# A change to a kernel

A Trainium2 kernel in Tile. Each change is traced through the code before it is run; then its result is given, and at the end why.

## The inputs

From the reference program:

~~~python
D_MODEL = 1024
BATCH = 1
SEQ = 1024
DEPTH = 1
CHUNK = 64
Q_BLOCK = 128
D_MIX = D_MODEL
DIFF_HEADS = 4
DIFF_QK_DIM = 64
DIFF_V_DIM = 2 * DIFF_QK_DIM
DIFF_WIDTH = DIFF_HEADS * DIFF_V_DIM
MLA_HEADS = 4
MLA_Q_RANK = 256
MLA_KV_RANK = 128
MLA_NOPE_DIM = 128
MLA_ROPE_DIM = 64
MLA_QK_DIM = MLA_NOPE_DIM + MLA_ROPE_DIM
MLA_V_DIM = 128
MLA_WIDTH = MLA_HEADS * MLA_V_DIM
ROPE_THETA = 10000.0
REL_BUCKETS = 32
REL_MAX_DIST = 128
RMS_EPS = 1e-6
NEG_INF = -1e30
COL_DIFF_Q = DIFF_HEADS * 2 * DIFF_QK_DIM
COL_DIFF_K = DIFF_HEADS * 2 * DIFF_QK_DIM
COL_DIFF_V = DIFF_WIDTH
COL_MLA_CQ = MLA_Q_RANK
COL_MLA_CKV = MLA_KV_RANK
COL_MLA_KR = MLA_ROPE_DIM
COL_GATE = D_MIX
IN_COLS = COL_DIFF_Q + COL_DIFF_K + COL_DIFF_V + COL_MLA_CQ + COL_MLA_CKV + COL_MLA_KR + COL_GATE
kernel_name = "hybrid_diffattn_mla_parallel_heads"
_drawn_inputs = setup_inputs
def setup_inputs(seed: int = 0) -> dict:
    key = jax.random.key(seed)
    ks = jax.random.split(key, 24)
    f32 = jnp.float32
    nrm = lambda k, shape, s: jax.random.normal(k, shape, f32) * s
    gain = lambda k, shape: 1.0 + 0.1 * jax.random.normal(k, shape, f32)
    x = jax.random.normal(ks[0], (BATCH, SEQ, D_MODEL), f32)
    c = jax.random.normal(ks[1], (BATCH, D_MODEL), f32)
    offset = jax.random.randint(ks[2], (BATCH, 1), 0, 1024, dtype=jnp.int32) * CHUNK
    positions = (offset + jnp.arange(SEQ, dtype=jnp.int32)[None, :]).astype(jnp.int32)
    return {
        "x": x,
        "c": c,
        "positions": positions,
        "rel_bias": nrm(ks[3], (REL_BUCKETS, DIFF_HEADS), 0.5),
        "ada_w": nrm(ks[4], (DEPTH, D_MODEL, 3 * D_MODEL), 0.5 * D_MODEL ** -0.5),
        "ada_b": nrm(ks[5], (DEPTH, 3 * D_MODEL), 0.02),
        "norm_g": gain(ks[6], (DEPTH, D_MODEL)),
        "w_in": nrm(ks[7], (DEPTH, D_MODEL, IN_COLS), D_MODEL ** -0.5),
        "diff_q_norm": gain(ks[8], (DEPTH, DIFF_QK_DIM)),
        "diff_k_norm": gain(ks[9], (DEPTH, DIFF_QK_DIM)),
        "diff_lambda": nrm(ks[10], (DEPTH, 4, DIFF_QK_DIM), 0.1),
        "diff_sub_norm": gain(ks[11], (DEPTH, DIFF_V_DIM)),
        "mla_q_a_norm": gain(ks[12], (DEPTH, MLA_Q_RANK)),
        "mla_kv_a_norm": gain(ks[13], (DEPTH, MLA_KV_RANK)),
        "w_uq": nrm(ks[14], (DEPTH, MLA_Q_RANK, MLA_HEADS * MLA_QK_DIM), MLA_Q_RANK ** -0.5),
        "w_uk": nrm(ks[15], (DEPTH, MLA_KV_RANK, MLA_HEADS * MLA_NOPE_DIM), MLA_KV_RANK ** -0.5),
        "w_uv": nrm(ks[16], (DEPTH, MLA_KV_RANK, MLA_HEADS * MLA_V_DIM), MLA_KV_RANK ** -0.5),
        "mla_q_norm": gain(ks[17], (DEPTH, MLA_QK_DIM)),
        "mla_k_norm": gain(ks[18], (DEPTH, MLA_QK_DIM)),
        "w_out": nrm(ks[19], (DEPTH, D_MIX, D_MODEL), D_MIX ** -0.5),
    }
def setup_inputs(seed=0):
    import zlib
    import numpy as np
    out = dict(_drawn_inputs(seed))
    spreads = {}
    factors = {'rel_bias': 3.541,
     'ada_b': 5.018,
     'norm_g': 4.028,
     'diff_q_norm': 8.0,
     'diff_k_norm': 8.0,
     'diff_lambda': 8.0,
     'diff_sub_norm': 4.566,
     'mla_q_a_norm': 8.0,
     'mla_kv_a_norm': 8.0,
     'w_uq': 4.119,
     'w_uk': 4.461,
     'mla_q_norm': 8.0,
     'mla_k_norm': 8.0}
    for name, (base, spread) in spreads.items():
        noise = np.random.default_rng([zlib.crc32(name.encode()), seed]).standard_normal(out[name].shape)
        drawn = base * np.exp(spread * noise) if base else spread * noise
        out[name] = __import__('jax').numpy.asarray(drawn.astype(out[name].dtype))
    for name, factor in factors.items():
        out[name] = (out[name] * factor).astype(out[name].dtype)
    return out
~~~

## The kernel

This version passes the check below. Parts that the changes do not touch are left out, as marked.

~~~python
import math
from contextlib import ExitStack
import concourse.bass as bass
import concourse.tile as tile
from concourse import mybir
from concourse.masks import make_identity
F32 = mybir.dt.float32
F32R = mybir.dt.float32r
I32 = mybir.dt.int32
AF = mybir.ActivationFunctionType
ALU = mybir.AluOpType
AX = mybir.AxisListType
PSUM = bass.MemoryType.PSUM
DRAM = bass.MemoryType.DRAM
P = 128
S = 1024
D = 1024
NT = S // P
KT = D // P
EPS = 1e-6
BIG = 1e30
MAGIC = 12582912.0
THRESH = (1, 2, 3, 4, 5, 6, 7, 8, 12, 16, 23, 32, 46, 64, 91)
LAM_INIT = 0.8 - 0.6 * math.exp(-0.3 * 0)
CQ, CKV, KR = 256, 128, 64
COL_DQ, COL_DK, COL_DV, COL_MLA, COL_G = 0, 512, 1024, 1536, 1984
INV_2PI_LIMBS = 6
W1 = 7
BANKS = {"a": 4, "b": 3, "t": 1}
class Fused:
    def __init__(self, ctx, tc, ins, out, general, tagname, flag=None):
        self.flag = flag
        self.ctx, self.tc, self.nc = ctx, tc, tc.nc
        self.i, self.out = ins, out
        self.general = general
        self.pre = tagname
    def pool(self, ctx, name, bufs=1, **kw):
        return ctx.enter_context(self.tc.tile_pool(name=self.pre + name, bufs=bufs, **kw))
    def mm3(self, out, wh, wl, xh, xl, start, stop):
        t = self.nc.tensor
        t.matmul(out, wh, xh, start=start, stop=False)
        t.matmul(out, wh, xl, start=False, stop=False)
        t.matmul(out, wl, xh, start=False, stop=stop)
    def rstd(self, out, ss, scale, pool):
        a, v = self.nc.scalar.activation, self.nc.vector
        n = out.shape[1]
        x = pool.tile([P, 8], F32, name="rsx", tag="rsv", bufs=4)[:, :n]
        t = pool.tile([P, 8], F32, name="rst", tag="rstt", bufs=4)[:, :n]
        v.tensor_scalar(x, ss, scale, EPS, op0=ALU.mult, op1=ALU.add)
        a(t, x, AF.Ln)
        a(t, t, AF.Exp, scale=-0.5)
        v.scalar_tensor_tensor(x, x, -0.5, t, op0=ALU.mult, op1=ALU.mult)
        v.tensor_tensor(x, x, t, op=ALU.mult)
        v.scalar_tensor_tensor(out, x, 1.5, t, op0=ALU.add, op1=ALU.mult)
    def act_tables(self):
        self.tc.keep_in_program_order(self.nc.scalar.preload_act_table_set("natural_log_exp_and_others"))
    def constants(self):
        nc, i = self.nc, self.i
        c = self.c = self.pool(self.ctx, "const")
        self.eps_t = c.tile([P, 1], F32, name="eps_t")
        nc.vector.memset(self.eps_t, EPS)
        self.ones = c.tile([P, P], F32, name="ones")
        nc.vector.memset(self.ones, 1.0)
        self.ident = c.tile([P, P], F32, name="ident")
        make_identity(nc, self.ident)
        self.ident_r = c.tile([P, P], F32R, name="ident_r")
        nc.vector.tensor_copy(self.ident_r, self.ident)
        d = nc.gpsimd.dma_start
        self.c_col = c.tile([P, KT], F32, name="c_col")
        nc.sync.dma_start(self.c_col, i["c"].rearrange("o (k p) -> p (o k)", p=P))
        self.ng = c.tile([P, KT], F32, name="ng")
        d(self.ng, i["norm_g"].rearrange("o (k p) -> p (o k)", p=P))
        self.adab = c.tile([P, 16], F32, name="adab")
        d(self.adab, i["ada_b"][0:1, 0:2048].rearrange("o (k p) -> p (o k)", p=P))
    def constants_late(self, c, tp):
        nc, i = self.nc, self.i
        v = nc.vector
        d = nc.sync.dma_start
        self.mqa = c.tile([P, 2], F32, name="mqa")
        self.mkva = c.tile([P, 1], F32, name="mkva")
        self.gsub = c.tile([P, 1], F32, name="gsub")
        self.gd = c.tile([P, 64], F32, name="gd")
        self.gm = c.tile([P, 64], F32, name="gm")
        self.gmc = c.tile([P, 1], F32, name="gmc")
        self.nlam = c.tile([P, 1], F32, name="nlam")
        raw = tp("craw")
        gd, gm, gmc, dl = raw[:, 0:64], raw[:, 64:128], raw[:, 128:129], raw[:, 256:512]
        col = lambda x: x.rearrange("o (k p) -> p (o k)", p=P)
        d(self.mkva, col(i["mla_kv_a_norm"]))
        d(self.mqa, col(i["mla_q_a_norm"]))
        d(self.gd, i["diff_q_norm"].to_broadcast([P, 64]))
        d(gd, i["diff_k_norm"].to_broadcast([P, 64]))
        d(self.gm, i["mla_q_norm"][:, P:].to_broadcast([P, 64]))
        d(gm, i["mla_k_norm"][:, P:].to_broadcast([P, 64]))
        d(self.gmc, col(i["mla_q_norm"][:, 0:P]))
        d(gmc, col(i["mla_k_norm"][:, 0:P]))
        d(self.gsub, col(i["diff_sub_norm"]))
        d(dl, i["diff_lambda"].rearrange("o f n -> o (f n)").to_broadcast([P, 256]))
        yield
        for g, other, n in ((self.gd, gd, 64), (self.gm, gm, 192), (self.gmc, gmc, 192)):
            v.scalar_tensor_tensor(g, g, -(float(n) ** -0.5), other, op0=ALU.mult, op1=ALU.mult)
        v.tensor_scalar(self.gsub, self.gsub, 1.0 - LAM_INIT, None, op0=ALU.mult)
        dl = dl.rearrange("p (a b n) -> p a b n", a=2, b=2)
        pr = raw[:, 512:640].rearrange("p (a n) -> p a n", a=2)
        ls = raw[:, 640:642]
        v.tensor_tensor(pr, dl[:, :, 0, :], dl[:, :, 1, :], op=ALU.mult)
        v.tensor_reduce(ls, pr, axis=AX.X, op=ALU.add)
        nc.scalar.activation(ls, ls, AF.Exp)
        v.tensor_tensor(self.nlam, ls[:, 1:2], ls[:, 0:1], op=ALU.subtract)
        v.tensor_scalar(self.nlam, self.nlam, -LAM_INIT, None, op0=ALU.add)
    def rope_tables(self, c, tp):
        nc, i = self.nc, self.i
        v = nc.vector
        self.cc = c.tile([P, NT, 64], F32, name="cc")
        self.sc = c.tile([P, NT, 64], F32, name="sc")
# ... lines 116 to 121 left out
        quarters = [q for n in range(3 if self.general else 2) for t in [tp(f"rope{n}")] for q in range(0, D, 256) for q in [t[:, q : q + 256]]]
        buf = lambda nm: quarters.pop().rearrange("p (t n) -> p t n", t=NT)
        ang = buf("ang")
        v.tensor_tensor(
# ... lines 126 to 130 left out
        def reduce_turns(t):
            v.tensor_scalar(n, t, MAGIC, None, op0=ALU.add)
            v.tensor_scalar(n, n, -MAGIC, None, op0=ALU.add)
            v.tensor_tensor(t, t, n, op=ALU.subtract)
# ... lines 135 to 173 left out
        hpi = c.tile([P, 1], F32, name="hpi")
        v.memset(hpi, math.pi / 2)
        sh = buf("sh")
        ch = buf("ch")
        nc.scalar.activation(sh, ang, AF.Sin, scale=0.5)
        nc.scalar.activation(ch, ab, AF.Sin, scale=-0.5, bias=hpi)
        s2 = n
        v.tensor_tensor(s2, sh, sh, op=ALU.mult)
        for h in range(2):
            v.tensor_scalar(self.cc[:, :, h * 32 : h * 32 + 32], s2, -2.0, 1.0, op0=ALU.mult, op1=ALU.add)
            stt(self.sc[:, :, h * 32 : h * 32 + 32], sh, -2.0 if h == 0 else 2.0, ch, op0=ALU.mult, op1=ALU.mult)
    def prologue(self):
        nc, i, c = self.nc, self.i, self.c
# ... lines 187 to 191 left out
        self.dk_d, self.dq_d = (spill.tile([8, P, S], F32, name=f"d{n}_d") for n in "kq")
        self.mkp_d, self.mqp_d = (spill.tile([4, P, S], F32, name=f"mp{n}_d") for n in "kq")
        self.mk_d, self.mq_d = (spill.tile([4, P, S], F32, name=f"m{n}_d") for n in "kq")
        self.dv_d, self.mv_d = (spill.tile([4, P, NT, P], F32, name=f"{n}v_d") for n in "dm")
        hp = self.pool(self.hctx, "h")
        xp = self.pool(xctx, "x", side="right")
        self.hTh = hp.tile([P, KT, S], F32R, name="hTh")
        xT = [[hp.tile([P, 512], F32, name="xTk", tag="hl", bufs=2 * KT) for _ in range(KT)] for _ in range(2)]
        self.hTl = [[], []]
        self.wctx = ExitStack()
        self.wp = self.pool(self.wctx, "w")
        self.act_tables()
        sc = self.silu_c = c.tile([P, KT], F32, name="silu_c")
        e = c.tile([P, KT], F32, name="e_c")
        a.activation(e, self.c_col, AF.Exp, scale=-1.0)
        v.tensor_scalar(e, e, 1.0, None, op0=ALU.add)
        v.reciprocal(e, e)
        v.tensor_tensor(sc, e, self.c_col, op=ALU.mult)
        ada = i["ada_w"][0].rearrange("(k p) n -> p k n", p=P)[:, :, 0 : 2 * D].rearrange("p k (h n) -> p k h n", h=2)
        x = i["x"][0].rearrange("(t p) n -> p t n", p=P)
        xs, adas = [], []
        unit = [], [], 448
        def load_x(s):
            xt = xp.tile([P, D], F32, name="xt", tag="xt", bufs=NT)
            nc.sync.dma_start(xt, x[:, s, :])
            xs.append(xt)
        def load_ada(k):
            t = xp.tile([P, KT, 2, P], F32, name="ada", tag="ada", bufs=3)
            for h in range(2):
                js = slice(4 * h, 4 * h + 4)
                for g in range(2):
                    nc.sync.dma_start(t[:, js, g, :], ada[:, js, g, k * P : k * P + P])
            adas.append(t)
        self.pctx = ExitStack()
        pt = self.pt = self.pool(self.pctx, "ps0", space=PSUM)
        ss = c.tile([P, NT], F32, name="ssx")
        rs = c.tile([P, NT], F32, name="rsx")
        self.ab = c.tile([P, KT, 2], F32, name="ab_mod")
        def gemv(k):
            ad = adas[k]
            g = xp.tile([P, 2, P], F32, name="gemv", tag="gemv", bufs=2)
            v.tensor_scalar(g, ad[:, 0], sc[:, 0:1], None, op0=ALU.mult)
            for j in range(1, KT):
                v.scalar_tensor_tensor(g, ad[:, j], sc[:, j : j + 1], g, op0=ALU.mult, op1=ALU.add)
            return g
        def modulation(k, g):
            m = pt.tile([P, 512], F32, name="mod", tag="t", bufs=1)
            for h in range(2):
                nc.tensor.matmul(m[:, h : h + 1], g[:, h, :], self.ones[:, 0:1], start=True, stop=True)
            ab = self.ab[:, k, :]
            v.tensor_scalar(ab[:, 0:1], m[:, 1:2], self.adab[:, KT + k : KT + k + 1], 1.0, op0=ALU.add, op1=ALU.add)
            v.tensor_tensor(ab[:, 0:1], ab[:, 0:1], self.ng[:, k : k + 1], op=ALU.mult)
            v.tensor_tensor(ab[:, 1:2], m[:, 0:1], self.adab[:, k : k + 1], op=ALU.add)
        def normed(b):
            for s in range(4 * b, 4 * b + 4):
                junk = xp.tile([P, D], F32, name="junk", tag="junk", bufs=1)
                a.activation(junk, xs[s], AF.Square, accum_out=ss[:, s : s + 1])
                self.rstd(rs[:, s : s + 1], ss[:, s : s + 1], 1.0 / D, c)
                nc.gpsimd.tensor_scalar(xs[s], xs[s], rs[:, s : s + 1], 0.0, op0=ALU.mult, op1=ALU.add)
        def transposed(b, ks, tags):
            ts = [pt.tile([P, 512], F32, name="xT", tag=t, bufs=BANKS[t]) for _, t in zip(ks, tags)]
            for j in range(4):
                for k, t in zip(ks, ts):
                    nc.tensor.transpose(t[:, j * P : j * P + P], xs[4 * b + j][:, k * P : k * P + P], self.ident)
            for k, t in zip(ks, ts):
                if k % 2 == 0:
                    a.copy(xT[b][k], t)
                else:
                    v.tensor_copy(xT[b][k], t)
        def modulated(b, k):
            h32 = xp.tile([P, 512], F32, name="h32", tag="h32", bufs=3)
            sl = slice(512 * b, 512 * b + 512)
            a.activation(h32, xT[b][k], AF.Identity, bias=self.ab[:, k, 1:2], scale=self.ab[:, k, 0:1])
            a.copy(self.hTh[:, k, sl], h32)
            self.hTl[b].append(hp.tile([P, 512], F32R, name="hTl", tag="hl", bufs=2 * KT))
            nc.gpsimd.tensor_tensor(self.hTl[b][k], h32, self.hTh[:, k, sl].bitcast(F32), op=ALU.subtract)
        acc = {}
        def step(k, tokens, after_hi=None):
            n = unit[2]
            hi, lo = unit[0][k], unit[1][k]
            for s in tokens:
                if k == 0:
                    tag = "a" if s < 4 else "b"
                    acc[s] = pt.tile([P, 512], F32, name="u1", tag=tag, bufs=BANKS[tag])
                x = self.hTh[:, k, s * P : s * P + P]
                nc.tensor.matmul(acc[s][:, :n], x, hi, start=k == 0, stop=False)
                nc.tensor.matmul(acc[s][:, :n], x, lo, start=False, stop=False)
            if after_hi is not None:
                after_hi()
            for s in tokens:
                x = self.hTl[s // 4][k][:, (s % 4) * P : (s % 4) * P + P]
                nc.tensor.matmul(acc[s][:, :n], x, hi, start=False, stop=k == KT - 1)
        load_w = lambda k: self.load_rows(unit, COL_MLA, k, pool=True)
        for s in range(4):
            load_x(s)
# ... lines 287 to 293 left out
        spare = lambda nm: xp.tile([P, D], F32, name=nm, tag="xt", bufs=NT)
        late = [self.constants_late(c, spare), self.rope_tables(c, spare)]
        with self.tc.manual_schedule(engines={mybir.EngineType.PE, mybir.EngineType.DVE}):
            g = gemv(0)
            transposed(0, range(KT), "aaaabbbt")
            modulation(0, g)
            g = gemv(1)
            modulated(0, 0)
            step(0, range(4))
            modulation(1, g)
            modulated(0, 1)
            load_ada(2)
            load_w(2)
            step(1, range(4))
            for k in range(KT):
                transposed(1, [k], "b")
                if k < 2:
                    modulated(1, k)
                if k == 1:
                    g = gemv(2)
            modulation(2, g)
            step(0, range(4, W1))
            step(1, range(4, W1))
            load_ada(3)
            load_w(3)
            g = gemv(3)
            for k in range(2, KT):
                if k + 2 < KT:
                    load_ada(k + 2)
                    load_w(k + 2)
                modulated(0, k)
                modulated(1, k)
                if k + 1 < KT:
                    step(k, range(W1), lambda: modulation(k + 1, g))
                else:
                    step(k, range(W1))
                if k + 2 < KT:
                    g = gemv(k + 2)
        for g in late:
            next(g)
        for g in late:
            next(g, None)
        self.act_tables()
# ... lines 337 to 339 left out
        self.lat = {}
        for s in range(W1):
            self.mla_latent(acc[s], s)
        for s in range(W1, NT):
            t = self.bank("t", "u1b")
            for k in range(KT):
                self.unit_mm(t, s, k, unit)
            self.mla_latent(t, s)
    def bank(self, tag, name):
        return self.pt.tile([P, 512], F32, name=name, tag=tag, bufs=BANKS[tag])
    def load_rows(self, unit, col, k, pool=None):
# ... lines 351 to 353 left out
        raw = self.wp.tile([P, 512], F32, name="wraw", tag="wraw", bufs=3)[:, :n]
        nc.sync.dma_start(raw, w[:, k, col : col + n])
        bufs = 10 if self.general else 12
        h = self.wp.tile([P, 512], F32R, name="wh", tag="wh", bufs=bufs)[:, :n]
        l = self.wp.tile([P, 512], F32R, name="wl", tag="wl", bufs=bufs)[:, :n]
        nc.scalar.copy(h, raw)
        (nc.gpsimd if k % 2 or pool else nc.vector).tensor_tensor(l, raw, h.bitcast(F32), op=ALU.subtract)
        hi.append(h)
        lo.append(l)
    def load_unit(self, col, n):
        unit = [], [], n
        for k in range(KT):
            self.load_rows(unit, col, k)
        return unit
    def unit_mm(self, acc, s, k, unit):
        hi, lo, n = unit
        sl = slice(s * P, s * P + P)
        self.mm3(acc[:, :n], self.hTh[:, k, sl], self.hTl[s // 4][k][:, (s % 4) * P : (s % 4) * P + P], hi[k][:, :n], lo[k][:, :n], k == 0, k == KT - 1)
    def evac_qk(self, ps, s, dst, gain):
        nc, v, tmp = self.nc, self.nc.vector, self.tmp
        sq = tmp.tile([P, 512], F32, name="sq", tag="sq", bufs=2)
        nc.scalar.activation(sq, ps, AF.Square)
        ss = tmp.tile([P, 8], F32, name="ss", tag="ss", bufs=2)
        v.tensor_reduce(ss, sq.rearrange("p (g n) -> p g n", g=8), axis=AX.X, op=ALU.add)
        r = tmp.tile([P, 8], F32, name="r", tag="r", bufs=2)
        self.rstd(r, ss, 1.0 / 64, tmp)
        x = tmp.tile([P, 8, 64], F32, name="xn", tag="xn", bufs=2)
        v.tensor_tensor(x, ps.rearrange("p (g n) -> p g n", g=8), r.unsqueeze(2).to_broadcast([P, 8, 64]), op=ALU.mult)
        if gain:
            nc.gpsimd.tensor_tensor(x, x, self.gd.unsqueeze(1).to_broadcast([P, 8, 64]), op=ALU.mult)
        xx = tmp.tile([P, 8, 2, 64], F32R, name="xx", tag="xx", bufs=2)
        nc.scalar.copy(xx[:, :, 0], x)
        v.tensor_tensor(xx[:, :, 1], x, xx[:, :, 0].bitcast(F32), op=ALU.subtract)
        def transpose():
            for b in range(2):
                t = self.pt.tile([P, 4, P], F32R, name="kt", tag="b", bufs=3)
                for j in range(4):
                    nc.tensor.transpose(t[:, j, :], xx[:, 4 * b + j].rearrange("p x n -> p (x n)"), self.ident_r)
                self.spill(dst, 4 * b, s, t, a=b == 0)
        return transpose
    def spill(self, dst, h0, s, t, a=True, scale=None):
        nc = self.nc
        st = self.tmp.tile([P, 4, P], F32, name="st", tag="st", bufs=5)
        src = t.bitcast(F32)
        if scale is not None:
            nc.scalar.activation(st, src, AF.Identity, scale=scale)
        elif a:
            nc.scalar.copy(st, src)
        else:
            nc.vector.tensor_copy(st, src)
        nc.sync.dma_start(dst[h0 : h0 + 4].rearrange("h p t -> p h t")[:, :, s * P : s * P + P], st)
    def evac_v(self, t, s, dst, a):
        st = self.tmp.tile([P, 512], F32, name="vst", tag="vst", bufs=2)
        if a:
            self.nc.scalar.copy(st, t)
        else:
            self.nc.vector.tensor_copy(st, t)
        self.nc.sync.dma_start(dst.rearrange("h p s n -> p h s n")[:, :, s, :], st.rearrange("p (h n) -> p h n", h=4))
    def mla_latent(self, t, s):
        nc, v, a, tmp = self.nc, self.nc.vector, self.nc.scalar, self.tmp
        sq = tmp.tile([P, 512], F32, name="sq", tag="sq", bufs=2)
        ss = tmp.tile([P, 8], F32, name="ss", tag="ss", bufs=2)
        r = tmp.tile([P, 8], F32, name="r", tag="r", bufs=2)
        a.activation(sq[:, 0:CQ], t[:, 0:CQ], AF.Square, accum_out=ss[:, 0:1])
        a.activation(sq[:, CQ:384], t[:, CQ:384], AF.Square, accum_out=ss[:, 1:2])
        v.tensor_scalar(ss[:, 0:1], ss[:, 0:1], CKV / CQ, None, op0=ALU.mult)
        self.rstd(r[:, 0:2], ss[:, 0:2], 1.0 / CKV, tmp)
        lat = tmp.tile([P, 448], F32, name="lat", tag="lat", bufs=NT)
        v.tensor_scalar(lat[:, 0:CQ], t[:, 0:CQ], r[:, 0:1], None, op0=ALU.mult)
# ... lines 423 to 425 left out
    def mla_weights(self):
        nc, v, a, i, tmp = self.nc, self.nc.vector, self.nc.scalar, self.i, self.tmp
        def load(src, n, g, nm):
            raw = tmp.tile([P, 768], F32, name="upraw", tag="upraw", bufs=1)
            nc.sync.dma_start(raw[:, :n], src)
            hi = tmp.tile([P, n], F32R, name=f"{nm}h")
            lo = tmp.tile([P, n], F32R, name=f"{nm}l")
            a.activation(hi, raw[:, :n], AF.Identity, scale=g)
            v.scalar_tensor_tensor(lo, raw[:, :n], g, hi.bitcast(F32), op0=ALU.mult, op1=ALU.subtract)
            return hi, lo
# ... lines 436 to 439 left out
    def rope(self, out, src, nh, s):
        g = self.nc.gpsimd
        t = self.tmp.tile([P, 4, 64], F32, name="rt", tag="rt", bufs=1)[:, :nh, :]
        bc = lambda x: x.unsqueeze(1).to_broadcast([P, nh, x.shape[-1]])
        g.tensor_tensor(t[:, :, 0:32], src[:, :, 32:64], bc(self.sc[:, s, 0:32]), op=ALU.mult)
        g.tensor_tensor(t[:, :, 32:64], src[:, :, 0:32], bc(self.sc[:, s, 32:64]), op=ALU.mult)
        g.tensor_tensor(out, src, bc(self.cc[:, s, :]), op=ALU.mult)
        g.tensor_tensor(out, out, t, op=ALU.add)
    def split(self, hi, lo, src):
        g = self.nc.gpsimd
        g.tensor_scalar(hi, src, 1.0, 0.0, op0=ALU.mult, op1=ALU.add)
        g.tensor_tensor(lo, src, hi.bitcast(F32), op=ALU.subtract)
    def mla_tile(self, s):
        nc, v, a, tmp, pt = self.nc, self.nc.vector, self.nc.scalar, self.tmp, self.pt
        lat = self.lat.pop(s)
        kpe = tmp.tile([P, 1, 64], F32, name="kpe", tag="kpe", bufs=1)
        self.rope(kpe, lat[:, 384:448].unsqueeze(1), 1, s)
        kps = tmp.tile([P, 1], F32, name="kps", tag="kps", bufs=2)
        sq = tmp.tile([P, 512], F32, name="sq", tag="sq", bufs=2)
        a.activation(sq[:, 0:64], kpe[:, 0, :], AF.Square, accum_out=kps)
        nc.gpsimd.tensor_tensor(kpe[:, 0, :], kpe[:, 0, :], self.gm, op=ALU.mult)
        t = pt.tile([P, 3, P], F32, name="ct", tag="b", bufs=3)
        for j in range(3):
            nc.tensor.transpose(t[:, j, :], lat[:, j * P : j * P + P], self.ident)
        ch = tmp.tile([P, 3, P], F32R, name="ch", tag="ch", bufs=1)
        cl = tmp.tile([P, 3, P], F32R, name="cl", tag="cl", bufs=1)
# ... lines 466 to 468 left out
        kn = pt.tile([P, 4, P], F32, name="kn", tag="b", bufs=3)
        self.mm3(kn.rearrange("p h n -> p (h n)"), ch[:, 2], cl[:, 2], *self.wk, True, True)
        ksq = tmp.tile([P, 4, P], F32, name="ksq", tag="sq", bufs=2)
        a.activation(ksq, kn, AF.Square)
        kss = tmp.tile([P, 4], F32, name="kss", tag="kss", bufs=2)
        v.tensor_reduce(kss, ksq, axis=AX.X, op=ALU.add)
        v.tensor_scalar(kss, kss, kps[:, 0:1], None, op0=ALU.add)
        kr = tmp.tile([P, 4], F32, name="krs", tag="krs", bufs=2)
        self.rstd(kr, kss, 1.0 / 192, tmp)
        kf = tmp.tile([P, 4, P], F32, name="kf", tag="kf", bufs=1)
        v.tensor_tensor(kf, kn, kr.unsqueeze(2).to_broadcast([P, 4, P]), op=ALU.mult)
        kp = tmp.tile([P, 4, 64], F32, name="kp", tag="kp", bufs=1)
# ... lines 481 to 483 left out
        kk = tmp.tile([P, 4, 2, 64], F32R, name="kk", tag="kk", bufs=1)
        self.split(kk[:, :, 0], kk[:, :, 1], kp)
        vv = pt.tile([P, 512], F32, name="vv", tag="b", bufs=3)
        self.mm3(vv, ch[:, 2], cl[:, 2], *self.wv, True, True)
        self.evac_v(vv, s, self.mv_d, True)
        qn = tmp.tile([P, 4, P], F32, name="qn", tag="qn", bufs=1)
        qp = tmp.tile([P, 4, 64], F32, name="qp", tag="qp", bufs=1)
        for b in range(2):
            qq = pt.tile([P, 2, 192], F32, name="qu", tag="b", bufs=3)
# ... lines 493 to 496 left out
            qsq = tmp.tile([P, 2, 192], F32, name="qsq", tag="sq", bufs=2)
            a.activation(qsq, qq, AF.Square)
            qss = tmp.tile([P, 2], F32, name="qss", tag="qss", bufs=2)
            v.tensor_reduce(qss, qsq, axis=AX.X, op=ALU.add)
            qr = tmp.tile([P, 2], F32, name="qrs", tag="qrs", bufs=2)
# ... lines 502 to 505 left out
        qe = tmp.tile([P, 4, 64], F32, name="qe", tag="qe", bufs=1)
        self.rope(qe, qp, 4, s)
        qk = tmp.tile([P, 4, 2, 64], F32R, name="qk", tag="qk", bufs=1)
        self.split(qk[:, :, 0], qk[:, :, 1], qe)
        yield
        for dst, src, gain in ((self.mk_d, kf, self.gmc[:, 0:1]), (self.mq_d, qn, None)):
            t = pt.tile([P, 4, P], F32, name="kqt", tag="b", bufs=3)
# ... lines 513 to 516 left out
        for dst, src in ((self.mkp_d, kk), (self.mqp_d, qk)):
            t = pt.tile([P, 4, P], F32R, name="kqp", tag="b", bufs=3)
# ... lines 519 to 521 left out
    def projections(self):
# ... lines 523 to 525 left out
        tiles = [self.mla_tile(s) for s in range(NT)]
# ... lines 527 to 534 left out
        late = []
        def token_unit(unit, evac):
            for s in range(NT):
                t = pt.tile([P, 512], F32, name="u", tag="a", bufs=4)
                for k in range(KT):
                    self.unit_mm(t, s, k, unit)
                late.append(evac(t, s))
                if len(late) > 1:
                    fn = late.pop(0)
                    if fn is not None:
                        fn()
                for step in mla.pop(0):
                    next(step, None)
# ... lines 548 to 554 left out
        for g in range(2):
            hi, lo, _ = self.load_unit(COL_G + 512 * g, 512)
            if g == 0:
# ... lines 558 to 560 left out
                if self.flag is not None:
                    position_flag(nc, self.i, self.flag, self.dp, pt.tile([P, 512], F32, name="pf", tag="t", bufs=1), self.ones)
            for h in range(4):
                sg = self.sgp.tile([P, S], F32, name=f"sg{4 * g + h}")
                self.sg.append(sg)
                hs = slice(h * P, h * P + P)
                for q in range(2):
                    t = pt.tile([P, 512], F32, name="u", tag="a", bufs=4)
# ... lines 569 to 576 left out
    def output_gate(self):
        nc, v, i, dp = self.nc, self.nc.vector, self.i, self.dp
        ada = i["ada_w"][0].rearrange("(k p) n -> p k n", p=P)
        g = self.gate = dp.tile([P, D], F32, name="gate")
        v.memset(g, 0.0)
        nc.gpsimd.dma_start(g[0:1, :], i["ada_b"][0:1, 2048:3072])
        for k in range(KT):
            t = dp.tile([P, D], F32, name="adag", tag="raw", bufs=2)
            nc.sync.dma_start(t, ada[:, k, 2048:3072])
            v.scalar_tensor_tensor(g, t, self.silu_c[:, k : k + 1], g, op0=ALU.mult, op1=ALU.add)
        for q in range(2):
            t = self.pt.tile([P, 512], F32, name="gps", tag="t", bufs=1)
            nc.tensor.matmul(t, self.ones, g[:, q * 512 : q * 512 + 512], start=True, stop=True)
            v.tensor_copy(self.gate[:, q * 512 : q * 512 + 512], t)
    def attention_setup(self):
# ... lines 592 to 595 left out
        mf = dp.tile([P, 256], F32, name="mf", tag="bt", bufs=2)
        v.memset(mf, 0.0)
        v.memset(mf[0:64, 192:256], BIG)
        self.mask = dp.tile([P, 256], F32R, name="mask")
        v.tensor_copy(self.mask, mf)
        rb = dp.tile([32, P], F32, name="rb")
        v.memset(rb, 0.0)
        nc.gpsimd.dma_start(rb[:, 0:4], i["rel_bias"])
        oh = dp.tile([32, 512], F32, name="oh", tag="raw", bufs=2)
        nc.gpsimd.dma_start(oh, i["cst"][0:32, 0:512])
        self.J = dp.tile([P, P], F32, name="J")
        nc.gpsimd.dma_start(self.J, i["cst"][:, 512:640])
        t = self.pt.tile([P, 512], F32, name="bv", tag="t", bufs=1)
        nc.tensor.matmul(t, rb, oh, start=True, stop=True)
        vec = dp.tile([4, 512], F32, name="vec", tag="raw", bufs=2)
        v.tensor_copy(vec, t[0:4, :])
        self.vec_d = self.pool(self.rctx, "dram", space=DRAM).tile([4, 512], F32, name="vec_d")
        nc.gpsimd.dma_start(self.vec_d, vec)
    def head_bias(self, h, ps):
        nc, v, dp = self.nc, self.nc.vector, self.dp
        rev = dp.tile([P, 256], F32, name="rev", tag="bt", bufs=2)
# ... lines 617 to 621 left out
        b = dp.tile([P, 256], F32, name="b", tag="bt", bufs=2)
        v.tensor_copy(b, t[:, 0:256])
        v.memset(b[0:64, 192:256], BIG)
        bh = dp.tile([P, 256], F32R, name="bh", tag="bh", bufs=1)
        bl = dp.tile([P, 256], F32R, name="bl", tag="bl", bufs=1)
        self.split(bh, bl, b)
        return [bh, bl]
    def load_split(self, src, hi, lo):
        raw = self.dp.tile([P, S], F32, name="raw", tag="raw", bufs=2)
        self.nc.sync.dma_start(raw, src)
        self.nc.scalar.copy(hi, raw)
        self.nc.gpsimd.tensor_tensor(lo, raw, hi.bitcast(F32), op=ALU.subtract)
    def load_v(self, pool, tag, src):
        vh, vl = (pool.tile([P, NT, P], F32R, name=f"v{x}", tag=tag, bufs=2) for x in "hl")
        flat = lambda t: t.rearrange("p s n -> p (s n)")
        self.load_split(flat(src), flat(vh), flat(vl))
        return vh, vl
    def diff_operands(self, h, ps=None):
# ... lines 640 to 643 left out
        for half in range(2):
            q = dp.tile([P, 2, 2, 512], F32R, name=f"dq{half}", tag="dq", bufs=2)
# ... lines 646 to 648 left out
            if half == 0:
                for c in range(2):
                    kT.append(dp.tile([P, S], F32R, name=f"dk{c}", tag="dk", bufs=2))
                    d(kT[c], self.dk_d[2 * h + c])
                vh, vl = self.load_v(dp, "dv", self.dv_d[h])
        if ps is None:
            ps = lambda: self.pt.tile([P, 512], F32, name="bt", tag="t", bufs=1)
        return kT, qT, vh, vl, None if self.general else self.head_bias(h, ps)
    def mla_operands(self, h):
        ap = self.ap
        d = self.nc.gpsimd.dma_start
        kh, kl, kp = (ap.tile([P, S], F32R, name=f"mk{x}", tag="mk", bufs=3) for x in "hlp")
        q = ap.tile([P, 2, S], F32R, name="mq", tag="mq", bufs=2)
        qp = ap.tile([P, 2, S], F32R, name="mqp", tag="mq", bufs=2)
# ... lines 663 to 670 left out
    def scores(self, passes, extra, gtile, p, mx, sm):
# ... lines 672 to 680 left out
        for c0, n in chunks:
            lg = self.ps.tile([P, 512], F32, name="lg", tag="lg", bufs=3)
# ... lines 683 to 698 left out
        nc.scalar.activation(p, p, AF.Exp, bias=mx, scale=-1.0, accum_out=sm)
    def ptile(self, c, pr, klen):
        if self.general:
            t = self.ap.tile([P, S], F32, name=f"p{c}", tag=f"p{c}", bufs=2 - c)
        else:
            k = pr if c == 0 else 2 + pr % 2
            t = self.ap.tile([P, (pr + 1) * 256], F32, name=f"p{c}", tag=f"p{c}_{k}", bufs=2)
        return t[:, :klen]
    def general_tile(self, row, i):
        if not self.general:
            return None
        t = self.ap.tile([P, S], F32, name="gt", tag="gt", bufs=1)
        self.nc.sync.dma_start(t, self.gen_d[row, i])
        return t
    def transpose_probs(self, pr, ptiles):
# ... lines 714 to 716 left out
        for b in range(nkb // 2):
            t = self.ps.tile([P, 512], F32, name="pt", tag="pt", bufs=2)
# ... lines 719 to 724 left out
            else:
                order = [(2 * b, 0), (2 * b, 1), (2 * b + 1, 0), (2 * b + 1, 1)]
                h = self.ap.tile([P, 512], F32R, name="pTh", tag="pTh", bufs=3)
                l = self.ap.tile([P, 512], F32R, name="pTl", tag="pTl", bufs=3)
# ... lines 729 to 737 left out
    def av(self, pT, vh, vl):
        acc = self.ps.tile([P, 512], F32, name="acc", tag="acc", bufs=2)
        n = len(pT)
        for j in range(n):
            ph, pl = pT[j]
            self.mm3(acc[:, 0:256], vh[:, j, :], vl[:, j, :], ph, pl, j == 0, j == n - 1)
        return acc[:, 0:256]
    def diff_probs(self, opnd, h, pr):
        nc, v, ap = self.nc, self.nc.vector, self.ap
        kT, qT, _, _, bias = opnd
        ptiles = []
        for j in range(2):
            i = 2 * pr + j
            klen = S if self.general else (i + 1) * P
            mx = ap.tile([P, 2], F32, name="mx", tag="mx", bufs=6)
            sm = ap.tile([P, 2], F32, name="sm", tag="sm", bufs=6)
# ... lines 754 to 766 left out
    def diff_out(self, opnd, h, pr, ptiles):
        pT = self.transpose_probs(pr, ptiles)
        acc = self.av(pT, opnd[2], opnd[3])
        o = self.ap.tile([P, 256], F32, name="o", tag="o", bufs=2)
        self.nc.scalar.copy(o, acc)
        sq = self.ap.tile([P, 256], F32, name="sqd", tag="sqd", bufs=2)
        self.nc.scalar.activation(sq, o, AF.Square)
        return lambda: self.diff_norm(h, pr, o, sq)
    def diff_norm(self, h, pr, o, sq):
        nc, v, a, ap, ps = self.nc, self.nc.vector, self.nc.scalar, self.ap, self.ps
        sl = slice(pr * 256, pr * 256 + 256)
        ms = ps.tile([P, 512], F32, name="ms", tag="m", bufs=1)
        nc.tensor.matmul(ms[:, 0:256], self.ones, sq, start=True, stop=True)
        a.activation(sq, ms[:, 0:256], AF.Ln, bias=self.eps_t, scale=1.0 / P)
        a.activation(sq, sq, AF.Exp, scale=-0.5)
        v.scalar_tensor_tensor(o, o, self.gsub[:, 0:1], sq, op0=ALU.mult, op1=ALU.mult)
        nc.gpsimd.tensor_tensor(self.sg[h][:, sl], o, self.sg[h][:, sl], op=ALU.mult)
    def mla_probs(self, opnd, h, pr):
# ... lines 785 to 787 left out
        for j in range(2):
            i = 2 * pr + j
            klen = S if self.general else (i + 1) * P
            mx = ap.tile([P, 2], F32, name="mx", tag="mx", bufs=6)
            sm = ap.tile([P, 2], F32, name="sm", tag="sm", bufs=6)
# ... lines 793 to 801 left out
    def mla_out(self, opnd, h, pr, ptiles):
        pT = self.transpose_probs(pr, ptiles)
        acc = self.av(pT, opnd[5], opnd[6])
        sl = slice(pr * 256, pr * 256 + 256)
        self.nc.vector.tensor_tensor(self.sg[4 + h][:, sl], acc, self.sg[4 + h][:, sl], op=ALU.mult)
    def attention(self):
# ... lines 808 to 812 left out
        zf = ap.tile([P, P], F32, name="zf", tag="o", bufs=2)
        v.memset(zf, 0.0)
        self.last = tuple(ap.tile([P, 512], F32R, name=f"last{x}") for x in "hl")
        for t in self.last:
            v.tensor_copy(t[:, 0:P], zf)
        bias_ps = lambda: self.ps.tile([P, 512], F32, name="bt", tag="m", bufs=1)
# ... lines 819 to 827 left out
        for n in range(len(steps) + ahead):
# ... lines 829 to 835 left out
            if n >= ahead:
# ... lines 837 to 840 left out
                if last and (k, h) == ("d", 1):
                    for j in self.order[:3]:
                        self.load_wout(j, *[wop.tile([P, D], F32R, name=f"wo{x}{j}") for x in "hl"])
                if last and (k, h) == ("d", 3):
                    for j, tag in zip(self.order[:4], ("dk", "dv", "dq", "dq")):
                        if tag == "dq":
                            t = self.dp.tile([P, 2, D], F32R, name=f"mix{j}", tag=tag, bufs=2)
                            self.mixed[j] = t[:, 0], t[:, 1]
                        else:
                            self.mixed[j] = tuple(self.dp.tile([P, D], F32R, name=f"mix{x}{j}", tag=tag, bufs=2) for x in "hl")
# ... lines 851 to 858 left out
    def load_wout(self, j, hi, lo):
        self.load_split(self.i["w_out"][0][j * P : j * P + P, :], hi, lo)
        self.wo[j] = hi, lo
    def output(self):
# ... lines 863 to 869 left out
        for n, j in enumerate(self.order):
            if j not in wo:
                self.load_wout(j, *[op.tile([P, D], F32R, name=f"wo{x}{j}") for x in "hl"])
            if j not in mixed:
                mixed[j] = tuple(op.tile([P, S], F32R, name=f"mix{x}{j}") for x in "hl")
                a.copy(mixed[j][0], self.sg[j])
                v.tensor_tensor(mixed[j][1], self.sg[j], mixed[j][0].bitcast(F32), op=ALU.subtract)
        def load_x(s):
            xt = op.tile([P, D], F32, name="xr", tag="xr", bufs=2)
            nc.sync.dma_start(xt, x[:, s, :])
            return xt
        def mm(acc, s, q, n):
            oh, ol = mixed[self.order[n]]
            wh, wl = wo[self.order[n]]
            sl = slice(s * P, s * P + P)
            cs = slice(q * 512, q * 512 + 512)
            self.mm3(acc, oh[:, sl], ol[:, sl], wh[:, cs], wl[:, cs], n == 0, n == 7)
        accs = {}
        for n in range(8):
            for s in (6, 7, 4, 5):
                for q in range(2):
                    if n == 0:
                        accs[s, q] = ps.tile([P, 512], F32, name="o", tag="o", bufs=8)
                    mm(accs[s, q], s, q, n)
        def finish(acc, s, q, xt):
            sl = slice(q * 512, q * 512 + 512)
            t = op.tile([P, 512], F32, name="yt", tag="yt", bufs=4)
            v.tensor_tensor(t, acc, self.gate[:, sl], op=ALU.mult)
            v.tensor_tensor(t, t, xt[:, sl], op=ALU.add)
            nc.sync.dma_start(y[:, s, sl], t)
# ... lines 900 to 903 left out
        for s in range(4):
            x1 = load_x(s)
            for q in range(2):
                acc = ps.tile([P, 512], F32, name="o", tag="o", bufs=8)
# ... lines 908 to 912 left out
    def general_tiles(self):
# ... lines 914 to 916 left out
        self.gen_d = dp.tile([5, NT, P, S], F32, name="gen_d")
        with ExitStack() as ctx:
            tp = self.pool(ctx, "gen")
            pos = i["positions"]
            ki = tp.tile([P, S], I32, name="ki")
            nc.sync.dma_start(ki, pos.to_broadcast([P, S]))
            qi = tp.tile([P, NT], I32, name="qi")
            nc.sync.dma_start(qi, pos.rearrange("o (t p) -> p (o t)", p=P))
            rb = tp.tile([P, P], F32, name="rb")
            nc.sync.dma_start(rb, i["rel_bias"].rearrange("b h -> (b h)").unsqueeze(0).to_broadcast([P, P]))
            def limbs(src, shape, nm):
                out = []
                for j, (sh, msk) in enumerate(((12, None), (None, 4095), (6, 63))):
                    t = tp.tile(shape, I32, name=f"{nm}t", tag=f"{nm}t")
# ... lines 931 to 936 left out
                    f = tp.tile(shape, F32, name=f"{nm}{j}")
# ... lines 938 to 942 left out
            for t in range(NT):
                dh = tp.tile([P, S], F32, name="dh", tag="dh", bufs=2)
                rel = tp.tile([P, S], F32, name="rel", tag="rel", bufs=2)
                v.tensor_scalar(dh, kh, qh[:, t : t + 1], None, op0=ALU.subtract)
                v.tensor_scalar(rel, kc, qc[:, t : t + 1], None, op0=ALU.subtract)
                mask = tp.tile([P, S], F32, name="mask", tag="mask", bufs=2)
# ... lines 949 to 953 left out
                n = tp.tile([P, S], F32, name="n", tag="n", bufs=2)
                v.scalar_tensor_tensor(n, rel, -1.0, rel, op0=ALU.mult, op1=ALU.max)
                bk = tp.tile([P, S], F32, name="bk", tag="bk", bufs=2)
# ... lines 957 to 959 left out
                for h in range(4):
                    b = tp.tile([P, S], F32, name="b", tag="b", bufs=2)
                    for k in range(32):
                        if k == 16:
                            continue
                        one = tp.tile([P, S], F32, name="one", tag="one", bufs=2)
# ... lines 966 to 971 left out
    def run(self):
        self.constants()
        if self.general:
            self.general_tiles()
        self.prologue()
        self.projections()
        self.attention()
        self.output()
def position_flag(nc, ins, flag, tp, ps, ones):
    v = nc.vector
    posi = tp.tile([P, NT], I32, name="posi")
    nc.gpsimd.dma_start(posi, ins["positions"].rearrange("o (t p) -> p (o t)", p=P))
    p0i = tp.tile([P, 1], I32, name="p0i")
    nc.gpsimd.dma_start(p0i, ins["positions"][0:1, 0:1].to_broadcast([P, 1]))
    pos = tp.tile([P, NT], F32, name="posn")
    p0 = tp.tile([P, 1], F32, name="p0")
    v.tensor_copy(pos, posi)
    v.tensor_copy(p0, p0i)
    ii = tp.tile([P, NT], I32, name="ii")
    nc.gpsimd.iota(ii, pattern=[[P, NT]], base=0, channel_multiplier=1)
    fi = tp.tile([P, NT], F32, name="fi")
    v.tensor_copy(fi, ii)
    bad = tp.tile([P, NT + 3], F32, name="bad")
# ... lines 995 to 998 left out
    q = tp.tile([P, 1], F32, name="q64")
    r = tp.tile([P, 1], F32, name="r64")
# ... lines 1001 to 1004 left out
    tot = tp.tile([P, 1], F32, name="totf")
    v.tensor_reduce(tot, bad, axis=AX.X, op=ALU.add)
    nc.tensor.matmul(ps[:, 0:1], ones, tot, start=True, stop=True)
    f = tp.tile([1, 1], F32, name="ff")
    v.tensor_scalar(f, ps[0:1, 0:1], 0.0, None, op0=ALU.is_gt)
    v.tensor_copy(flag, f)
def hybrid_layer(tc, ins, out, mode="both"):
    with ExitStack() as ctx:
        nc = tc.nc
        flag = ctx.enter_context(tc.tile_pool(name="flag", bufs=1)).tile([1, 1], I32, name="flag") if mode == "both" else None
# ... lines 1015 to 1025 left out
_INS = [
# ... lines 1027 to 1029 left out
def _constants():
    import numpy as np
    cst = np.zeros((P, 704), np.float32)
    for j in range(511):
        rel = j - 255
        n = abs(rel)
        b = sum(n >= t for t in THRESH) + (16 if rel > 0 else 0)
        cst[b, j] -= 1.0
        cst[15, j] += 1.0
    cst[np.arange(P), 512 + P - 1 - np.arange(P)] = 1.0
    cst[:, 640:672] = (10000.0 ** (-np.arange(32) / 32.0)).astype(np.float32)
    return cst
def kernel(**inputs):
# ... lines 1043 to 1047 left out
    for name in _INS:
        a = _np.ascontiguousarray(inputs[name])
        arrays[f"in_{name}_dram"] = a
        args[name] = nc.dram_tensor(f"in_{name}_dram", a.shape, mybir.dt.from_np(a.dtype), kind="ExternalInput").ap()
    a = _constants()
    arrays["in_cst_dram"] = a
    args["cst"] = nc.dram_tensor("in_cst_dram", a.shape, F32, kind="ExternalInput").ap()
    out = nc.dram_tensor("out_0_dram", (1, S, D), F32, kind="ExternalOutput").ap()
# ... lines 1056 to 1060 left out
~~~

## The check

Each version is built for the chip and then run in the instruction-level simulator with its race detector on. The run must end, and the outputs must be finite and agree with the reference within bounds. A version can fail by a data race, a semaphore race, a deadlock, NaN or inf, wrong values, a read of memory that it has not written, or a refusal by the build. The simulator fills memory that was never written with NaN and refuses most reads of bytes that still belong to an earlier tile. Tile gives a tile its slot at its first write; tiles of one tag take their slots in the order in which the code first writes them, while other ready work may be reordered; a deadlock over slots is found when the kernel is built.

## Change 1, to the kernel above

~~~diff
--- before.py
+++ after.py
@@ -46,11 +46,14 @@
         n = out.shape[1]
         x = pool.tile([P, 8], F32, name="rsx", tag="rsv", bufs=4)[:, :n]
         t = pool.tile([P, 8], F32, name="rst", tag="rstt", bufs=4)[:, :n]
-        v.tensor_scalar(x, ss, scale, EPS, op0=ALU.mult, op1=ALU.add)
-        a(t, x, AF.Ln)
+        a(t, ss, AF.Ln, bias=self.eps_t, scale=scale)
         a(t, t, AF.Exp, scale=-0.5)
-        v.scalar_tensor_tensor(x, x, -0.5, t, op0=ALU.mult, op1=ALU.mult)
-        v.tensor_tensor(x, x, t, op=ALU.mult)
+        v.tensor_scalar(x, ss, -0.5 * scale, -0.5 * EPS, op0=ALU.mult, op1=ALU.add)
+        if n == 1:
+            v.scalar_tensor_tensor(x, t, x, t, op0=ALU.mult, op1=ALU.mult)
+        else:
+            v.tensor_tensor(x, x, t, op=ALU.mult)
+            v.tensor_tensor(x, x, t, op=ALU.mult)
         v.scalar_tensor_tensor(out, x, 1.5, t, op0=ALU.add, op1=ALU.mult)
     def act_tables(self):
         self.tc.keep_in_program_order(self.nc.scalar.preload_act_table_set("natural_log_exp_and_others"))
@@ -227,14 +230,18 @@
         ss = c.tile([P, NT], F32, name="ssx")
         rs = c.tile([P, NT], F32, name="rsx")
         self.ab = c.tile([P, KT, 2], F32, name="ab_mod")
-        def gemv(k):
+        gs = {}
+        def gemv(k, js=range(KT)):
             ad = adas[k]
-            g = xp.tile([P, 2, P], F32, name="gemv", tag="gemv", bufs=2)
-            v.tensor_scalar(g, ad[:, 0], sc[:, 0:1], None, op0=ALU.mult)
-            for j in range(1, KT):
-                v.scalar_tensor_tensor(g, ad[:, j], sc[:, j : j + 1], g, op0=ALU.mult, op1=ALU.add)
-            return g
-        def modulation(k, g):
+            for j in js:
+                if j == 0:
+                    g = gs[k] = xp.tile([P, 2, P], F32, name="gemv", tag="gemv", bufs=2)
+                    v.tensor_scalar(g, ad[:, 0], sc[:, 0:1], None, op0=ALU.mult)
+                else:
+                    g = gs[k]
+                    v.scalar_tensor_tensor(g, ad[:, j], sc[:, j : j + 1], g, op0=ALU.mult, op1=ALU.add)
+        def modulation(k):
+            g = gs.pop(k)
             m = pt.tile([P, 512], F32, name="mod", tag="t", bufs=1)
             for h in range(2):
                 nc.tensor.matmul(m[:, h : h + 1], g[:, h, :], self.ones[:, 0:1], start=True, stop=True)
@@ -253,11 +260,12 @@
             for j in range(4):
                 for k, t in zip(ks, ts):
                     nc.tensor.transpose(t[:, j * P : j * P + P], xs[4 * b + j][:, k * P : k * P + P], self.ident)
-            for k, t in zip(ks, ts):
-                if k % 2 == 0:
-                    a.copy(xT[b][k], t)
-                else:
-                    v.tensor_copy(xT[b][k], t)
+            return ts
+        def copied(b, k, t):
+            if k % 2 == 0:
+                a.copy(xT[b][k], t)
+            else:
+                v.tensor_copy(xT[b][k], t)
         def modulated(b, k):
             h32 = xp.tile([P, 512], F32, name="h32", tag="h32", bufs=3)
             sl = slice(512 * b, 512 * b + 512)
@@ -294,46 +302,50 @@
         spare = lambda nm: xp.tile([P, D], F32, name=nm, tag="xt", bufs=NT)
         late = [self.constants_late(c, spare), self.rope_tables(c, spare)]
         with self.tc.manual_schedule(engines={mybir.EngineType.PE, mybir.EngineType.DVE}):
-            g = gemv(0)
-            transposed(0, range(KT), "aaaabbbt")
-            modulation(0, g)
-            g = gemv(1)
+            gemv(0)
+            banks = transposed(0, range(KT), "aaaabbbt")
+            copied(0, 0, banks[0])
+            gemv(1, range(3))
+            modulation(0)
             modulated(0, 0)
+            gemv(1, range(3, KT))
+            for k in range(1, KT):
+                copied(0, k, banks[k])
             step(0, range(4))
-            modulation(1, g)
+            modulation(1)
             modulated(0, 1)
             load_ada(2)
             load_w(2)
             step(1, range(4))
             for k in range(KT):
-                transposed(1, [k], "b")
+                copied(1, k, transposed(1, [k], "b")[0])
                 if k < 2:
                     modulated(1, k)
-                if k == 1:
-                    g = gemv(2)
-            modulation(2, g)
+                gemv(2, [k])
             step(0, range(4, W1))
-            step(1, range(4, W1))
+            modulation(2)
             load_ada(3)
             load_w(3)
-            g = gemv(3)
+            gemv(3)
+            step(1, range(4, W1))
+            modulation(3)
             for k in range(2, KT):
                 if k + 2 < KT:
                     load_ada(k + 2)
                     load_w(k + 2)
+                    gemv(k + 2)
                 modulated(0, k)
                 modulated(1, k)
-                if k + 1 < KT:
-                    step(k, range(W1), lambda: modulation(k + 1, g))
-                else:
-                    step(k, range(W1))
+                step(k, range(W1))
                 if k + 2 < KT:
-                    g = gemv(k + 2)
-        for g in late:
-            next(g)
-        for g in late:
-            next(g, None)
-        self.act_tables()
+                    modulation(k + 2)
+                if k == KT - 3:
+                    for g in late:
+                        next(g)
+                if k == KT - 2:
+                    for g in late:
+                        next(g, None)
+                    self.act_tables()
         xctx.close()
         self.tctx = ExitStack()
         self.tmp = self.pool(self.tctx, "tmp", side="right")
~~~

### Trace

1. The hunks, in the diff's order.
 - `rstd`: Ln now reads `ss` with `bias=self.eps_t`; `x` is computed after it; for `n == 1` one `scalar_tensor_tensor(x, t, x, t)` replaces two operations. Tags `rsv`, `rstt`.
 - `gemv`: takes a range `js` and keeps its tile in `gs`; `modulation(k)` pops it. Tags `gemv` (bufs 2), `ada` (bufs 3), PSUM tag `t` (bufs 1).
 - `transposed` returns its PSUM tiles; `copied(b, k, t)` is now a separate call.
 - Main sequence: the copies of block 0 are moved, the gemv pieces are interleaved, modulation moves ahead of or after other steps, and the `late` generators and `act_tables` run inside the manual schedule at k = 5 and k = 6.

2. `rstd` arithmetic. With m = scale·ss + EPS, t = exp(-0.5·ln m). Old: x = -0.5·m·t·t, then (x + 1.5)·t. New: x = -0.5·scale·ss - 0.5·EPS = -0.5·m, then for n = 1 (t·x)·t, otherwise x·t·t. The value is the same. `eps_t` is a [P,1] tile written by `memset` in `constants`, which `run` calls first. In `scalar_tensor_tensor(x, t, x, t)` the pointer scalar is x[P,1] and the output is that same single element per partition, so the one element is consumed before its result lands. Operands are all SBUF, and all start at partition 0. The Ln and the later `tensor_scalar` both only read `ss`. The order of first writes of `rsx` against `rst` changes, but those are two separate tags with 4 slots each. This hunk holds.

3. `gs` bookkeeping. The calls are gemv 0 (all), gemv 1 (j 0 to 2), modulation 0, gemv 1 (j 3 to 7), modulation 1, gemv 2 (j = k for eight trips), modulation 2, gemv 3, modulation 3, then for k = 2..5 gemv k+2 and modulation k+2. Each j runs once, j = 0 comes first, and each pop finds its key. At most two gemv tiles live at once: tile 2 is first written after modulation 0 and 1 are in the code. `modulated(·, k)` reads `self.ab[:, k]`: k = 2 follows modulation 2, k = 4 follows modulation 4 at the end of trip 2, k = 7 follows modulation 7 at the end of trip 5. Values are in place before their readers.

4. `ada` slots. Tile 3 needs tile 0's slot, whose last reader is gemv 0; tile 4 is loaded at trip k = 2 and needs tile 1, read by gemv 1, already complete in order; tile 7 at trip 5 needs tile 4, read at trip 2. The initial loads of tiles 0 and 1 lie in the left-out lines 287 to 293, but neither index is loaded in the printed schedule and the old code needed them likewise. No cycle appears from this tag.

5. PSUM tags during block 0. BANKS is a 4, b 3, t 1: eight banks, all of PSUM. `transposed(0, range(KT), "aaaabbbt")` zips k with tags: k = 0..3 on `a`, k = 4, 5, 6 on `b`, k = 7 on `t`. The transposes write all eight, so every bank is occupied afterwards. The tile of k = 7 holds the only `t` slot until its last reader, `copied(0, 7, banks[7])`, has run. Since 7 % 2 is 1, that reader is `v.tensor_copy(xT[b][k], t)` on VectorE.

6. The question is who next wants the `t` slot. After `copied(0, 0, banks[0])`, which is a ScalarE copy and frees one `a` bank only, comes `gemv(1, range(3))` and then `modulation(0)`. It does `m = pt.tile([P, 512], F32, name="mod", tag="t", bufs=1)`, and its first write is `nc.tensor.matmul(m[:, h : h + 1], ...)`. That matmul needs the slot that banks[7] holds.
 In the old code `transposed` ended with its eight copies, so the copy of k = 7 preceded modulation 0 on VectorE.
 In the new code `copied(0, k, banks[k])` for k = 1..7 stands after `modulation(0)`, `modulated(0, 0)` and `gemv(1, range(3, KT))`.

7. Does the order on VectorE bind? The block is `manual_schedule(engines={PE, DVE})`, so the two engines' instructions are placed by hand in code order; this reading of the name is the one assumption. The VectorE order is then:
 - gemv 0, 8 operations;
 - gemv 1, j = 0, 1, 2;
 - modulation 0: `v.tensor_scalar(ab[:, 0:1], m[:, 1:2], ...)`, a multiply, `v.tensor_tensor(ab[:, 1:2], m[:, 0:1], ...)`;
 - gemv 1, j = 3..7;
 - copies for k = 1, 3, 5, 7.
 The first operation of modulation 0 reads m[:, 1:2], so it waits for the second matmul (h = 1). The matmul waits for the `t` slot. The slot waits for `tensor_copy` of k = 7. That copy is in the same VectorE order behind the modulation operation, and the Trainium skill says VectorE's queue is strict FIFO. The ring is closed: modulation 0 on VectorE → matmul on TensorE → slot `t` → copy of k = 7 → modulation 0.

8. Is there another way out? A second `t` slot does not exist, since `"t": 1` and `bufs=1`. Tiles m and banks[7] share one pool `pt` and one tag, so no bank of `a` or `b` can serve. banks[7] has no other path to release: its copy reads the whole tile and no other engine can do it. `xT` uses tag `hl` with 16 slots and fills at most 16 across both blocks together with `hTl`, which recycles as `modulated` consumes; this gives no escape. The ring needs no timing: it holds on every run if the order on DVE is kept.

9. Remaining places, briefly.
 - `transposed(1, [k], "b")`: the three `b` banks of block 0 are released by copies k = 4, 5, 6, which precede in code, and each trip's copy follows its transposes. No ring there.
 - `step(0, range(4))` takes `a` after copies 0 to 3; those precede it.
 - Modulation 1 and later find `t` free, because each earlier m is read right after its matmuls.
 - `late` at k = 5: the `xt` slots it reuses were last read by the block 1 transposes, earlier in order. `rope_tables` is partly left out and not judged further.
 - `act_tables` at k = 6 follows the Sin activations in code; later ScalarE work in trip 7 is Identity and copies.

10. Weighing. The arithmetic, the gemv pieces and the slots of `ada`, `gemv`, `a` and `b` hold. The single-slot `t` tag does not: modulation 0 asks for the bank of transpose tile 7 while the VectorE copy that would free it stands behind modulation 0's own reads. It arises at the start of the kernel and in the build's slot allocation, before anything runs. The residual doubt is whether the manual schedule really keeps VectorE in code order. The forecast is a deadlock found when the kernel is built.

Verdict before the run: it deadlocks (chance of passing: 5 in 100).

### Result

The version deadlocked.

~~~text
DeadlockException: Deadlock detected!
Tile mod_302 (needed by I-303, InstMatmult from kernel.py::247) is waiting for a slot of tag 't' of pool 'f_ps0' (bufs=1); all of that tag's slots are held by xT_264.
Tile ada_495 (needed by I-496, InstDMACopy from kernel.py::226) is waiting for a slot of tag 'ada' (without tag= or offset=, a tile's tag is its name) of pool 'f_x' (bufs=3); all of that tag's slots are held by ada_147, ada_352, ada_460.
Tile wh_1061 (needed by I-1063, InstTensorCopy from kernel.py::371) is waiting for a slot of tag 'wh' (without tag= or offset=, a tile's tag is its name) of pool 'f_w' (bufs=12); all of that tag's slots are held by wh_1037, wh_1043, wh_1049, wh_1055, wh_143, wh_154, wh_359, wh_467, wh_502, wh_559, wh_616, wh_673.
Tile wraw_1077 (needed by I-1078, InstDMACopy from kernel.py::367) is waiting for a slot of tag 'wraw' (without tag= or offset=, a tile's tag is its name) of pool 'f_w' (bufs=3); all of that tag's slots are held by wraw_1059, wraw_1065, wraw_1071.
If the tiles on a line above must be live at the same time, raise bufs= for their tag or give some of them another tag.
  line 1068, in kernel: with tile.TileContext(nc) as tc:
~~~

## Trying a fix

Steps 5 to 7 of the trace already found this: mod_302 waits for the only slot of tag `t`, held by xT_264, the k = 7 tile. Its VectorE copy must precede `modulation(0)`; the other copies hold no `t` slot and may stay deferred. The remaining lines likely follow from this stall.

~~~diff
--- before.py
+++ after.py
@@ -306,9 +306,10 @@
             banks = transposed(0, range(KT), "aaaabbbt")
             copied(0, 0, banks[0])
+            copied(0, KT - 1, banks[KT - 1])
             gemv(1, range(3))
             modulation(0)
             modulated(0, 0)
             gemv(1, range(3, KT))
-            for k in range(1, KT):
+            for k in range(1, KT - 1):
                 copied(0, k, banks[k])
             step(0, range(4))
~~~

The copy of k = 7 now stands ahead of modulation 0 on VectorE, waits for its transposes and frees tag `t` for modulation 0. All eight copies still occur once, and the `hl` tag still has 16 slots. With gemv 1 unblocked, `ada`, `wh` and `wraw` should drain as before. The remaining risk is the `late` generators inside the manual schedule, whose left-out lines may hide a second fault. Chance of passing: 85 in 100.

The patched version passed the check.

The run confirms that moving one copy was enough: the patched version passed, so the stall on `t` hid no second fault that the check finds. It was not run on a chip. The patch cures the fault and gives up the deferral of one copy of seven, which VectorE now does ahead of `gemv(1, range(3))` and modulation 0. The pass covers all hunks together and proves none alone.

## Why change 1 failed

The rule, from the message with the code: where an engine's instructions keep code order, the last reader of a one-slot tag's old tile must not stand, on its own engine, behind a reader of that tag's new tile. In the kernel before the change, `transposed` ended with all eight copies, before `modulation(0, g)`, so the slot was free in time.

On a chip. The build stops while the instructions are being ordered, so no program exists and nothing reaches a chip.

The trace in hindsight. The forecast was right, and steps 5 to 7 decided it. The message confirms the tag, the holder of its slot and the waiting tile; the rest of the ring is read from the code, and the pass after moving that one copy bears it out.

Step 4 is not refuted by the wait on `ada`, which was gone once the ring was open.

Step 8 is false in "no other engine can do it": `a.copy` on ScalarE serves even k in the same function and could read this bank too.

The assumption in step 7, that the block keeps code order, fits both results. Step 9's remarks on the `late` generators rest partly on left-out lines; the pass shows no fault there. Step 9 is also inexact in naming only the block 1 transposes as last readers of the `xt` slots: the first four of the eight `x` tiles are last read by the block 0 transposes, which come earlier still, so its conclusion stands.

To carry over. When a copy out of a one-slot PSUM tag is moved later in a hand-ordered block, check that it does not come, on its own engine, behind a reader of the next tile of that tag.
